# A change to a kernel

A Trainium2 kernel in Tile. Each change is traced through the code before it is run; then its result is given, and at the end why.

## The inputs

From the reference program:

~~~python
D_MODEL = 1024
BATCH = 1
SEQ = 1024
DEPTH = 1
CHUNK = 64
N_META = 16
EPS = 1e-6
ATT_HEADS = 8
ATT_KV_HEADS = 2
ATT_HEAD_DIM = 64
WINDOW = 128
WINDOW_CHUNKS = WINDOW // CHUNK
GLA_HEADS = 4
GLA_DK = 64
GLA_DV = 128
GLA_GATE_RANK = 16
GLA_GATE_TEMP = 16.0
D_FF = 2816
ATT_Q = ATT_HEADS * ATT_HEAD_DIM
ATT_KV = ATT_KV_HEADS * ATT_HEAD_DIM
GLA_QK = GLA_HEADS * GLA_DK
GLA_V = GLA_HEADS * GLA_DV
SPLITS = (ATT_Q, ATT_KV, ATT_KV, GLA_QK, GLA_QK, GLA_V, GLA_V, GLA_GATE_RANK, D_MODEL, D_MODEL)
D_IN = ATT_Q + 2 * ATT_KV + 2 * GLA_QK + 2 * GLA_V + GLA_GATE_RANK + 2 * D_MODEL
kernel_name = "hybrid_swa_sink_alibi_gla_macaron_meta"
_drawn_inputs = setup_inputs
def setup_inputs(seed: int = 0) -> dict:
    key = jax.random.key(seed)
    ks = jax.random.split(key, 24)
    f32 = jnp.float32
    def nrm(k, shape, scale):
        return jax.random.normal(k, shape, f32) * scale
    def gain(k, shape):
        return 1.0 + 0.02 * jax.random.normal(k, shape, f32)
    return {
        "x": nrm(ks[0], (BATCH, SEQ, D_MODEL), 1.0),
        "meta_tokens": nrm(ks[1], (N_META, D_MODEL), 1.0),
        "ffn1_norm": gain(ks[2], (DEPTH, D_MODEL)),
        "ffn1_w_gate": nrm(ks[3], (DEPTH, D_MODEL, D_FF), D_MODEL ** -0.5),
        "ffn1_w_up": nrm(ks[4], (DEPTH, D_MODEL, D_FF), D_MODEL ** -0.5),
        "ffn1_w_down": nrm(ks[5], (DEPTH, D_FF, D_MODEL), D_FF ** -0.5),
        "mix_norm": gain(ks[6], (DEPTH, D_MODEL)),
        "w_in": nrm(ks[7], (DEPTH, D_MODEL, D_IN), D_MODEL ** -0.5),
        "gla_gate_w": nrm(ks[8], (DEPTH, GLA_GATE_RANK, GLA_QK), GLA_GATE_RANK ** -0.5),
        "gla_gate_b": nrm(ks[9], (DEPTH, GLA_QK), 0.1),
        "gla_out_norm": gain(ks[10], (DEPTH, GLA_DV)),
        "att_sinks": nrm(ks[11], (DEPTH, ATT_HEADS), 1.0),
        "w_branch_att": nrm(ks[12], (DEPTH, ATT_Q, D_MODEL), ATT_Q ** -0.5),
        "w_branch_gla": nrm(ks[13], (DEPTH, GLA_V, D_MODEL), GLA_V ** -0.5),
        "w_out": nrm(ks[14], (DEPTH, D_MODEL, D_MODEL), D_MODEL ** -0.5),
        "ffn2_norm": gain(ks[15], (DEPTH, D_MODEL)),
        "ffn2_w_gate": nrm(ks[16], (DEPTH, D_MODEL, D_FF), D_MODEL ** -0.5),
        "ffn2_w_up": nrm(ks[17], (DEPTH, D_MODEL, D_FF), D_MODEL ** -0.5),
        "ffn2_w_down": nrm(ks[18], (DEPTH, D_FF, D_MODEL), D_FF ** -0.5),
        "final_norm": gain(ks[19], (D_MODEL,)),
    }
def setup_inputs(seed=0):
    import zlib
    import numpy as np
    out = dict(_drawn_inputs(seed))
    spreads = {}
    factors = {'ffn1_norm': 5.711,
     'mix_norm': 4.098,
     'gla_gate_b': 3.993,
     'gla_out_norm': 8.0,
     'att_sinks': 64.0,
     'ffn2_norm': 20.742,
     'final_norm': 8.045}
    for name, (base, spread) in spreads.items():
        noise = np.random.default_rng([zlib.crc32(name.encode()), seed]).standard_normal(out[name].shape)
        drawn = base * np.exp(spread * noise) if base else spread * noise
        out[name] = __import__('jax').numpy.asarray(drawn.astype(out[name].dtype))
    for name, factor in factors.items():
        out[name] = (out[name] * factor).astype(out[name].dtype)
    return out
~~~

## The kernel

This version passes the check below. Parts that the changes do not touch are left out, as marked.

~~~python
from contextlib import ExitStack
import concourse.bass as bass
import concourse.tile as tile
from concourse import mybir
from concourse.masks import make_identity
from concourse._compat import with_exitstack
F32 = mybir.dt.float32
F32R = mybir.dt.float32r
BF16 = mybir.dt.bfloat16
U32 = mybir.dt.uint32
I32 = mybir.dt.int32
AF = mybir.ActivationFunctionType
ALU = mybir.AluOpType
PSUM = bass.MemoryType.PSUM
P = 128
# ... lines 16 to 33 left out
):
# ... lines 35 to 85 left out
        def raw(self, views, eng=None):
            pool = self.rs[self.j % len(self.rs)]
            self.j += 1
            raw = pool.tile([P, 1024], F32, tag="raw", name="raw")
# ... lines 90 to 92 left out
        def cut(self, raw, cols=1024, eng=None, pinned=False):
# ... lines 94 to 103 left out
    ALLROWS = slice(0, P)
# ... lines 105 to 113 left out
    NAMES = [n for _, _, n in PRODUCTS]
# ... lines 115 to 120 left out
        return r_main.tile([P, 1024], F32, tag="raw", name="raw")
# ... lines 122 to 129 left out
    class Seven:
# ... lines 131 to 157 left out
        def plain_raw(self, views, raw=None):
# ... lines 159 to 162 left out
        def plain_cut(self, raw, eng=None, whole=True):
# ... lines 164 to 171 left out
        def plain_weights(self, views, raw=None):
# ... lines 173 to 228 left out
        def pump(self):
            free = not self.pending
            if self.pending:
                self.pending.pop(0)()
# ... lines 233 to 331 left out
        def two_features(self, f):
# ... lines 333 to 352 left out
            h0, h1 = slice(0, q), slice(q, 2 * q)
# ... lines 354 to 374 left out
            def between():
                pump()
                if steps:
                    steps.pop(0)()
# ... lines 379 to 425 left out
        def down(self, h_src):
            self.h = [[None] * 2 for _ in range(KT)]
# ... lines 428 to 436 left out
            for step in range(2 * NG):
                half = step % 2
                last = step == 2 * NG - 1
                for i, (r, c) in enumerate(WHERE):
# ... lines 441 to 450 left out
                    w = made.pop(0)
# ... lines 452 to 464 left out
                    if step and i in (1, 4):
                        if step > 1:
                            m, c, x = coming.pop(0)
                            nc.vector.tensor_add(self.h[m][c], self.h[m][c], x)
                        if old and not last:
                            m, c = old.pop(0)
# ... lines 471 to 533 left out
    extra = [ffn1.operand(False, "rawx", F32)[:, 0:1024] for _ in range(2)]
# ... lines 535 to 542 left out
    def warm(n):
        for _ in range(n):
# ... lines 545 to 551 left out
    head_raws = [raw_tile() for _ in range(2)]
# ... lines 553 to 573 left out
        a, to = xt[t][0:w, :], xs[0:w, t:t + 1]
# ... lines 575 to 579 left out
    def turn_x(q, m):
        c, c0, n = CH[q]
        sl = slice(m * P, (m + 1) * P)
# ... lines 583 to 594 left out
    def first_put(q, m, ps):
# ... lines 596 to 598 left out
        g, cols = vec[:, G1 + m:G1 + m + 1], slice(c0, c0 + n)
# ... lines 600 to 614 left out
        raw = s_pool.tile([P, WB], F32, tag="s", name="xr")[:, 0:n]
# ... lines 616 to 690 left out
    def later():
        while behind:
            behind.pop(0)()
# ... lines 694 to 705 left out
    def emptied(f, q):
        return lambda: empty(f, q, done.pop((f, q)))
    def out_of(f, q):
        def go():
            rest = head_out(f, q, done.pop((f, q), None))
# ... lines 711 to 753 left out
    def between(n, k):
        if (n, k) in (("T2", 1), ("T2", 3), ("T1", 2), ("T1", 3)):
            ends.pop(0)()
# ... lines 757 to 766 left out
    wo_dram = {x: dram.tile([4, P, 1024], F32, name=f"wo{x}") for _, x, _ in MIXED}
    FIRST = [NF - LAST + f for f in range(LAST)] + [0]
    gu_dram = {f: {x: dram.tile([P, 1024], F32, name=f"gu{f}{x}") for _, x, _ in MIXED} for f in FIRST}
# ... lines 770 to 813 left out
    class Spare:
# ... lines 815 to 819 left out
        def turn(self, free):
            self.now += 1
            for x in self.lanes:
                if x.job is None and self.jobs and x.at <= self.now:
                    what, of = self.jobs.pop(0)
# ... lines 825 to 845 left out
    sqs = [ffn1.operand(True, "sqs", F32) for _ in range(3)]
# ... lines 847 to 885 left out
        for to, at, n in ((c * 512, 0, 512), (S + 8 * c, 512, NM // 2)):
# ... lines 887 to 898 left out
    for c in range(2):
        if c:
            more_sqs = [ffn1.operand(True, "sq2", F32) for _ in range(2)]
# ... lines 902 to 940 left out
    CH_T = [(0, 512), (512, 256), (768, 272)]
# ... lines 942 to 949 left out
    def run_late():
        while late:
            late.pop(0)()
# ... lines 953 to 992 left out
        raw = wt.raw(cols_view(w_in, C_GL, NM))
# ... lines 994 to 1148 left out
    for m in range(-4, 16, 2):
# ... lines 1150 to 1152 left out
        if m == 10:
            later_parts.rest()
            q_raws = [load_q(i, 0, ttile("qr")) for i in range(4)]
        others = [decay(*x) for x in pieces.pop(0)] if m >= KT else []
        xs = {}
        for i in range(7):
# ... lines 1159 to 1165 left out
            gate_evac(m, i, group.product(i, made.pop(0), g8.tops, cols, 0, m), xs)
            if m == 14 and i > 4:
                first_w.append(wt.cut(first_raws[i - 5]))
            if m < KT:
                later_parts.turn(True)
            for o in others:
                next(o, None)
        group, follow = follow, gate_weights(m + 4) if m + 4 < 16 else None
    manual.__exit__(None, None, None)
    g7.close()
    r1.close()
    wt.ws = [w_main]
    def project_units(views, chunks, evac, raw=None, cut=None, k0=0):
        state = {}
        def unit(c0, n):
            if "w" not in state:
                state["w"] = ktiles(cut or wt.cut(raw or wt.raw(views)))
            wh, wl = state["w"]
            ps = bank("pj")
            turned = [[x[(k + k0) % KT] for k in range(KT)] for x in (wh, wl, u_hi, u_lo)]
            mm(ps[:, 0:n], *turned[0:2], *[[t[:, c0:c0 + n] for t in x] for x in turned[2:4]])
            run_late()
            evac(ps, c0, n)
        return [lambda c=c: unit(*c) for c in chunks]
    right = ExitStack()
    qp = right.enter_context(tc.tile_pool(name="qp", bufs=1, side="right", reuse_waits="tile"))
    mix, att = ExitStack(), ExitStack()
    g_pool = mix.enter_context(tc.tile_pool(name="gp", bufs=3))
    ap_ = att.enter_context(tc.tile_pool(name="att", bufs=1, reuse_waits="tile"))
    MB = 18
    KB = P + MB
    W = 3 * 64 + MB
    qs = [qp.tile([P, 16, 256], F32R, tag="qs", name=f"qs{g}", bufs=2, align_bytes=128) for g in range(2)]
    kh = [ap_.tile([P, 8 * KB], F32R, name=f"kh{g}") for g in range(2)]
    kl = ap_.tile([P, 8 * KB], F32R, name="kl")
    vcat = ap_.tile([P, 8 * KB], F32, name="vcat")
    vz = [ap_.tile([P, 3, 7 * 64], F32R, name=f"vz{i}") for i in range(3)]
    bias = ap_.tile([P, 8, W], F32, name="bias")
    def blocks(t):
        return t.rearrange("p (a b) -> p a b", b=KB)
    zero = sml.tile([P, 64], F32, tag="zero", name="zero", bufs=1)
    nc.gpsimd.memset(zero, 0.0)
    for t in (kh[0], kh[1], kl, vcat):
        nc.gpsimd.tensor_copy(blocks(t)[:, :, NM:MB], zero[:, 0:8 * (MB - NM)].rearrange("p (a b) -> p a b", b=MB - NM))
    for t in vz:
        nc.gpsimd.tensor_copy(t[:, :, 320:384], zero.unsqueeze(1).to_broadcast([P, 3, 64]))
    def build_bias():
        sink = sml.tile([P, 8], F32, tag="sink", name="sink", bufs=1)
        nc.gpsimd.dma_start(out=sink, in_=att_sinks.rearrange("o h -> (o h)").partition_broadcast(P))
        for par in range(2):
            ndi = ap_.tile([P, 512], I32, tag="pt", name="ndi", bufs=6)[:, 0:W]
            nd = ap_.tile([P, 512], F32, tag="pt", name="nd", bufs=6)[:, 0:W]
            nb = P if par == 0 else 64
            nc.gpsimd.memset(ndi[:, nb:nb + MB], 0)
            nc.gpsimd.iota(ndi[:, 0:nb], pattern=[[-1, nb]], base=P, channel_multiplier=1)
            nc.gpsimd.iota(ndi[:, nb + MB:W], pattern=[[-1, W - MB - nb]], base=P - nb, channel_multiplier=1)
            nc.gpsimd.tensor_copy(nd, ndi)
            for c0, n in ((0, nb), (nb + MB, W - MB - nb)):
                nc.gpsimd.tensor_scalar(nd[64:P, c0:c0 + n], nd[64:P, c0:c0 + n], -64.0, None, op0=ALU.add)
            pos = ap_.tile([P, 512], F32, tag="pt", name="pos", bufs=6)[:, 0:W]
            nc.gpsimd.tensor_scalar(pos, nd, 0.0, 2.0, op0=ALU.max, op1=ALU.mult)
            nc.gpsimd.tensor_sub(nd, pos, nd)
            for ga in range(4):
                for hh in range(2):
                    hd, rows = 2 * ga + hh, slice(hh * 64, hh * 64 + 64)
                    b = bias[rows, par * 4 + ga, :]
                    nc.gpsimd.tensor_scalar(b, nd[rows, :], -8.0 * 2.0 ** -(hd + 1), None, op0=ALU.mult)
                    nc.gpsimd.tensor_scalar(b[:, nb + NM:nb + NM + 1], sink[rows, hd:hd + 1], 8.0, None, op0=ALU.mult)
                    nc.gpsimd.memset(b[:, nb + NM + 1:nb + MB], NEG)
    build_bias()
    def ev_k(ps, c0, n):
        fr, p0 = min(n, S - c0) // P, c0 // P
        parts = [(lambda t, p: blocks(t)[p, p0:p0 + fr, MB:KB], lambda p: ps[p, 0:fr * P].rearrange("p (a b) -> p a b", b=P))]
        if c0 + n == T:
            parts.append((lambda t, p: blocks(t)[p, :, 0:NM], lambda p: ps[p, n - NM:n].unsqueeze(1).to_broadcast([p.stop - p.start, 8, NM])))
        lo_, hi_ = slice(0, 64), slice(64, P)
        for dst, src in parts:
            for g, own, other in ((0, lo_, hi_), (1, hi_, lo_)):
                nc.scalar.copy(dst(kh[g], own), src(own))
                nc.scalar.copy(dst(kh[g], other), src(own))
                nc.vector.tensor_sub(dst(kl, own), src(own), dst(kh[g], own).bitcast(F32))
    def ev_v(ps, c0, n):
        fr, p0 = min(n, S - c0) // P, c0 // P
# ... lines 1249 to 1256 stand in the diff
            nc.vector.tensor_sub(qs[g][other, ch, i * 64:i * 64 + 64], src, hi.bitcast(F32))
    firsts = [project_units(None, [CH_T[0], CH_T[2], CH_T[1]], e, cut=w, k0=4) for e, w in zip((ev_k, ev_v), first_w)]
# ... lines 1259 to 1267 stand in the diff
    def values(j):
        b = j * KB
        ps = bank("vt")
        nc.tensor.transpose(ps[:, 0:P], vcat[:, b + MB:b + KB], ident)
        nc.tensor.transpose(ps[0:64 + MB, P:2 * P], vcat[:, b:b + MB + 64], ident)
        last = j == 7
        if not last:
            nc.tensor.transpose(ps[0:64 + MB, 2 * P:3 * P], vcat[:, b + MB + 64:b + KB + MB], ident)
        v = vz[j % 3]
        ne = 1 if last else 2
        def dst(rows, k, n, b0, step):
            return v.rearrange("p k (b d) -> p k b d", d=64)[rows, k:k + n, b0:b0 + step + 1:step, :]
        for rows, k, n in ((slice(0, P), 0, 1), (slice(0, 64 + MB), 1, ne)):
            src = ps[rows, k * P:(k + n) * P].rearrange("p (k b d) -> p k b d", b=2, d=64)
            nc.scalar.copy(dst(rows, k, n, 0, 3), src)
            nc.scalar.copy(dst(rows, k, n, 4, 2), src)
            nc.vector.tensor_sub(dst(rows, k, n, 1, 1), src, dst(rows, k, n, 0, 3).bitcast(F32))
    class Att:
        pass
    def scores(c):
        s = Att()
        j, par = c // 2, c % 2
        if c == 0:
            off, w = 0, 64 + MB
        elif c == 1:
            off, w = 0, KB
        else:
            off, w = ((j - 1) * KB + MB, W) if par == 0 else ((j - 1) * KB + MB + 64, W)
        s.w, s.c = w, c
        mx = sml.tile([P, 4], F32, tag="mx", name="mx")
        sm = sml.tile([P, 4], F32, tag="sm", name="sm")
        s.p = ap_.tile([P, 4, W], F32, tag="p", name="p", bufs=2)
        ps = [bank("sp"), bank("sp")]
        for n, (a, g) in enumerate([(a, g) for a in range(2) for g in range(2)] * 2):
            q = qs[g][:, c, a * P:(a + 1) * P]
            o = ps[g][:, a * 256:a * 256 + w]
            if n < 4:
                nc.tensor.matmul(o, q, kh[g][:, off:off + w], start=(a == 0), stop=False, skip_group_check=True)
            else:
                own = slice(g * 64, g * 64 + 64)
                nc.tensor.matmul(o, q[own], kl[own, off:off + w], start=False, stop=True, skip_group_check=True)
        for g in range(2):
            for a in range(2):
                ga = 2 * g + a
                nc.vector.tensor_tensor_reduce(
                    s.p[:, ga, 0:w], ps[g][:, a * 256:a * 256 + w], bias[:, par * 4 + ga, W - w:W], 1.0, -3.0e38,
                    op0=ALU.add, op1=ALU.max, accum_out=mx[:, ga:ga + 1])
        nc.vector.tensor_scalar(mx, mx, -0.125, None, op0=ALU.mult)
        for ga in range(4):
            s.last = nc.scalar.activation(s.p[:, ga, 0:w], s.p[:, ga, 0:w], AF.Exp, bias=mx[:, ga:ga + 1], scale=0.125, accum_out=sm[:, ga:ga + 1])
        nc.vector.reciprocal(sm, sm)
        for ga in range(4):
            nc.vector.tensor_scalar(s.p[:, ga, 0:w], s.p[:, ga, 0:w], sm[:, ga:ga + 1], None, op0=ALU.mult)
        return s
    def turn(s):
        c = s.c
        j, par = c // 2, c % 2
        if par == 0:
            kinds = ([(0, P, j - 1, 0)] if c else []) + [(s.w - 64 - MB, 64 + MB, j, 1)]
        else:
            kinds = ([(0, 64 + MB, j - 1, 2)] if c > 1 else [(0, MB, 0, 1)]) + [(s.w - P, P, j, 0)]
        s.parts = []
        for off, k, vj, vk in kinds:
            ps = bank("tp")
            for ga in range(4):
                nc.tensor.transpose(ps[0:k, ga * P:(ga + 1) * P], s.p[:, ga, off:off + k], ident)
            hi = ap_.tile([P, 512], F32R, tag="pt", name="pth", bufs=6)[0:k, :]
            lo = ap_.tile([P, 512], F32R, tag="pt", name="ptl", bufs=6)[0:k, :]
            split(hi, lo, ps[0:k, :])
            s.parts.append((hi, lo, vz[vj % 3][0:k, vk, :]))
    def attend(s):
        c = s.c
        po = bank("po")
        for g in range(2):
            ops = []
            for hi, lo, v in s.parts:
                cols = slice(g * 256, g * 256 + 256)
                ops += [(v[:, g * P:(g + 1) * P], hi[:, cols]), (v[:, 256 + g * 64:384 + g * 64], lo[:, cols])]
            for n, (a, b) in enumerate(ops):
                nc.tensor.matmul(po[:, g * 256:(g + 1) * 256], a, b, start=(n == 0), stop=(n == len(ops) - 1))
        t, u = ttile("t"), ttile("u")
        groups = ((0, slice(0, 64), slice(64, P)), (1, slice(64, P), slice(0, 64)))
        for g, own, other in groups:
            cols = slice(g * 256, g * 256 + 256)
            nc.scalar.copy(qs[0][own, c, :], po[own, cols])
            nc.scalar.copy(t[own, 0:256], po[other, cols])
        for g, own, other in groups:
            cols = slice(g * 256, g * 256 + 256)
            nc.vector.tensor_sub(u[own, 0:256], po[own, cols], qs[0][own, c, :].bitcast(F32))
        nc.vector.tensor_add(qs[1][:, c, :], u[:, 0:256], t[:, 0:256])
    slots = []
    for i in range(4):
        us = project_units(cols_view(w_in, C_GV + i * P), CH_T, ev_tok(i))
        slots += [us[0:1], us[1:3]]
    for i in range(1, 4):
        slots += [[u] for u in project_units(cols_view(w_in, C_GR + i * P), CH_FR, ev_keep(gr_dram[i]))]
    class Frames:
        def __init__(self, v):
            self.v = v
        def __getitem__(self, i):
            return self.v[:, i[1].start // 64:i[1].stop // 64, :]
    def branch_weights(state, views, k=4):
        raw = wt.raw(views)
        state["w"] = ktiles(wt.cut(raw, pinned=True), 2 * P, k)
    def branch_units(views, y, m0, load, evac, k=4, state=None):
        state = {} if state is None else state
        def unit(m, c0, n):
            if "w" not in state:
                state["w"] = ktiles(wt.cut(wt.raw(views)), 2 * P, k)
            wh, wl = state["w"]
            l = load(m0 + m, c0, n)
            ps = bank("br")
            mm(ps[:, 0:n], [t[:, m * P:(m + 1) * P] for t in wh], [t[:, m * P:(m + 1) * P] for t in wl],
               [t[:, c0:c0 + n] for t in y[0]], [t[:, c0:c0 + n] for t in y[1]])
            evac(ps, m0 + m, c0, n, l)
        return [lambda m=m, c=c: unit(m, *c) for c in CH_FR for m in range(2)]
    def load_a(m, c0, n):
        g = g_pool.tile([P, 512], F32, tag="g", name="ga")
        nc.sync.dma_start(out=g[:, 0:n], in_=gates[m, :, c0:c0 + n])
        return g[:, 0:n]
    def ev_a(ps, m, c0, n, g):
        nc.vector.tensor_mul(g, ps[:, 0:n], g)
        nc.sync.dma_start(out=gates[m, :, c0:c0 + n], in_=g)
    ya = [[Frames(q[:, :, i * 64:i * 64 + 64]) for i in range(4)] for q in qs]
    fill = []
    for m0 in range(0, KT, 2):
        views = [(slice(g * 64, g * 64 + 64), lambda r: r.rearrange("p (k m) -> p k m", k=4),
                  w_branch_att[g * 256:(g + 1) * 256, m0 * P:(m0 + 2) * P].rearrange("(i d) m -> d i m", d=64)) for g in range(2)]
        fill.append(branch_units(views, ya, m0, load_a, ev_a))
    fill = fill[0][0:2] + fill[1][0:2] + fill[0][2:4] + fill[1][2:4] + fill[2] + fill[3]
    slots += [[fill.pop(0), fill.pop(0)] for _ in range(2)]
    cur = scores(0)
# ... lines 1400 to 1405 stand in the diff
        if c < 15:
            nxt = scores(c + 1)
# ... lines 1408 to 1415 stand in the diff
            u()
        attend(cur)
        cur = nxt
    run_late()
    att.close()
    ybs = ExitStack()
    yb_pool = ybs.enter_context(tc.tile_pool(name="yb", bufs=8))
    gla = ExitStack()
    gp = gla.enter_context(tc.tile_pool(name="gla", bufs=2))
    def gtile(name, dt=F32):
        return gp.tile([P, T], dt, tag="b", name=name)
    ins = {}
    for p in range(2):
        for x, src in (("km", scaled_dram["km"][p]), ("qm", scaled_dram["qm"][p]), ("kd", scaled_dram["kd"][p]),
                       ("v", gv_dram[2 * p]), ("qi", scaled_dram["qi"][p]), ("w", gv_dram[2 * p + 1])):
            ins[x, p] = atile(f"g{x}{p}")
            nc.sync.dma_start(out=ins[x, p][:, 0:S], in_=src)
            if x == "kd":
                nc.sync.dma_start(out=ins[x, p][:, S:T], in_=km_dram[p])
    gvm = [gp.tile([NM, P], F32, name=f"gvm{i}", bufs=1) for i in range(4)]
    for i in range(4):
        nc.sync.dma_start(out=gvm[i], in_=gvm_dram[i])
    tri = gp.tile([P, P], F32, name="tri", bufs=1)
    nc.gpsimd.memset(tri, 1.0)
    nc.gpsimd.affine_select(out=tri, in_=tri, pattern=[[1, P]], compare_op=ALU.is_ge, fill=0.0, base=0, channel_multiplier=-1)
    attb = [[[gp.tile([P, P], F32, name=f"attb{p}{k}{i}", bufs=1) for i in range(2)] for k in range(2)] for p in range(2)]
    for t in [t for a in attb for b in a for t in b]:
        nc.gpsimd.memset(t, 0.0)
    ssq = gp.tile([P, 2, 8, 2], F32, name="ssq", bufs=1)
    yb = [[yb_pool.tile([P, S], F32R, tag="yb", name=f"yb{hl}{i}", align_bytes=128) for i in range(4)] for hl in "hl"]
    def by_pair(t, c0=0, n=P):
        return t[:, 0:S].rearrange("p (a b) -> p a b", b=P)[:, :, c0:c0 + n]
    class Gla:
        def __init__(self, p):
            self.p = p
            self.k, self.q, self.qi, self.kd = [ins[x, p] for x in ("km", "qm", "qi", "kd")]
            self.v = [ins["v", p], ins["w", p]]
            self.dec = dec[p]
        def begin(self):
            p, d = self.p, self.kd
            self.kt = gtile(f"kt{p}")
            pm = bank("km")
            nc.tensor.transpose(pm[0:NM, 0:P], d[:, S:T], ident)
            km = gp.tile([NM, P], F32, tag="km", name="km", bufs=2)
            nc.vector.tensor_copy(km, pm[0:NM, 0:P])
            for c0, n in CH_FR:
                pt = bank("kt")
                for i in range(4):
                    nc.tensor.transpose(pt[:, i * P:(i + 1) * P], d[:, c0 + i * P:c0 + (i + 1) * P], ident)
                nc.scalar.copy(self.kt[:, c0:c0 + n], pt)
            self.km = km
            self.o = [atile(f"o{2 * p + i}") for i in range(2)]
        def state(self):
            p, km = self.p, self.km
            self.st = gp.tile([P, P], F32, tag="st", name="st", bufs=4)
            kv_ps = bank("kv")
            for i in range(2):
                nc.tensor.matmul(kv_ps[i * 64:i * 64 + 64, 0:P], km[:, i * 64:i * 64 + 64], gvm[2 * p + i], start=True, stop=True)
            nc.vector.tensor_copy(self.st, kv_ps[:, 0:P])
        def products(self, j):
            c = j * P
            for i in range(2):
                rows = slice(i * 64, i * 64 + 64)
                ps = bank("at")
                nc.tensor.matmul(ps[:, 0:P], self.k[rows, c:c + P], self.q[rows, c:c + P], start=True, stop=True)
                nc.vector.copy_predicated(attb[self.p][j % 2][i], tri.bitcast(U32), ps[:, 0:P])
        def step(self, j):
            p, c = self.p, j * P
            pos = [bank("go")[:, 0:P] for _ in range(2)]
            for i in range(2):
                nc.tensor.matmul(pos[i], attb[p][j % 2][i], self.v[i][:, c:c + P], start=True, stop=False, skip_group_check=True)
            for i in range(2):
                rows = slice(i * 64, i * 64 + 64)
                nc.tensor.matmul(pos[i], self.qi[rows, c:c + P], self.st[rows, :], start=False, stop=True, skip_group_check=True)
            for i in range(2):
                po = pos[i]
                sq = gp.tile([P, P], F32, tag="sq", name="sq", bufs=2)
                nc.scalar.activation(sq[:, 0:P], po, AF.Square, accum_out=ssq[:, p, j, i:i + 1])
                nc.vector.tensor_copy(self.o[i][:, c:c + P], po)
            if j < 7:
# ... lines 1496 to 1501 left out
        def end(self, c):
            pairs = slice(4 * c, 4 * c + 4)
# ... lines 1504 to 1525 left out
    for _ in range(4):
        fill.pop(0)()
    for g in heads:
        g.state()
    for j in range(8):
# ... lines 1531 to 1533 left out
        if j % 2 == 0 and len(fill) > 4:
            fill.pop(0)()
# ... lines 1536 to 1542 left out
    gla_states = [{} for _ in gla_views]
# ... lines 1544 to 1546 left out
    while fill:
        fill.pop(0)()
# ... lines 1549 to 1642 left out
        to = {"T1": "B11", "T3": "B12", "T2": "B22", "T4": "B21"}[name]
# ... lines 1644 to 1662 left out
    def first_tops(ks):
        for k in ks:
            rescale(k, 0)
        xs = [ffn2.operand(True, "tb") for _ in ks]
# ... lines 1667 to 1685 left out
    for n, (i, k) in enumerate(steps):
        kind, _, name = STEPS[i]
        loads[n + AHEAD]()
        fresh = kind not in banks
        if fresh:
            banks[kind] = [bank(f"p{kind}") for _ in range(4)]
        w, x = cut_w.pop((i, k)), wtop[name, k]
# ... lines 1693 to 1699 left out
        while waiting and (i, k) in ((1, 0), (2, 0)):
            waiting.pop(0)()
# ... lines 1702 to 1732 left out
    def head_product(j, i, ps, first, between={}):
# ... lines 1734 to 1736 left out
        w = head_w.pop((j, i))
# ... lines 1738 to 1889 left out
~~~

## The check

Each version is built for the chip and then run in the instruction-level simulator with its race detector on. The run must end, and the outputs must be finite and agree with the reference within bounds. A version can fail by a data race, a semaphore race, a deadlock, NaN or inf, wrong values, a read of memory that it has not written, or a refusal by the build. The simulator fills memory that was never written with NaN and refuses most reads of bytes that still belong to an earlier tile. Tile gives a tile its slot at its first write; tiles of one tag take their slots in the order in which the code first writes them, while other ready work may be reordered; a deadlock over slots is found when the kernel is built.

## Change 1, to the kernel above

~~~diff
--- before.py
+++ after.py
@@ -1249,8 +1249,9 @@
         nc.vector.tensor_copy(blocks(vcat)[:, p0:p0 + fr, MB:KB], ps[:, 0:fr * P].rearrange("p (a b) -> p a b", b=P))
         if c0 + n == T:
             nc.vector.tensor_copy(blocks(vcat)[:, :, 0:NM], ps[:, n - NM:n].unsqueeze(1).to_broadcast([P, 8, NM]))
-    def put_q(i, c, raw):
-        for g, own, other in ((0, slice(0, 64), slice(64, P)), (1, slice(64, P), slice(0, 64))):
+    def put_q(i, c, raw, groups=(0, 1)):
+        for g in groups:
+            own, other = slice(g * 64, g * 64 + 64), slice(64 - g * 64, P - g * 64)
             ch = slice(c * 8, c * 8 + 8)
             hi, src = qs[g][own, ch, i * 64:i * 64 + 64], raw[own, :].rearrange("p (a b) -> p a b", b=64)
             nc.scalar.copy(hi, src)
@@ -1259,9 +1260,9 @@
     for k in range(4):
         for i, x in enumerate(halves_of(k, 1)):
             nc.sync.dma_start(out=x.bitcast(F32), in_=b12_dram[k, i])
+    firsts[0][0]()
     for i in range(4):
         put_q(i, 0, q_raws[i])
-    firsts[0][0]()
     firsts[1][0]()
     firsts[0][1]()
     firsts[1][1]()
@@ -1400,6 +1401,7 @@
     for u in (firsts[0][2], firsts[1][2]):
         u()
     values(0)
+    q_late = []
     for c in range(16):
         nxt = None
         turn(cur)
@@ -1408,8 +1410,10 @@
         if c < 4:
             q_raws.append(load_q(c, 1, g_pool.tile([P, 512], F32, tag="g", name="qr")))
         if 0 < c < 5:
+            q_late += [(c - 1, 1, q_raws[3 + c], (g,)) for g in range(2)]
+        for _ in range(min(len(q_late), 2 if c == 3 else 1)):
             with tc.issue_after(nxt.last.ins):
-                put_q(c - 1, 1, q_raws[3 + c])
+                put_q(*q_late.pop(0))
         if c % 2 == 0 and c < 14:
             values(c // 2 + 1)
         for u in slots[c]:
~~~

### Trace

1. Hunks in order.
   - Hunk 1: `put_q` gains `groups=(0, 1)` and computes `own, other` from `g`. It touches `qs[g]` and `raw`.
   - Hunk 2: `firsts[0][0]()` moves ahead of the four `put_q(i, 0, q_raws[i])`. It touches bank "pj", `kh` and `kl`.
   - Hunk 3: an empty list `q_late` is created.
   - Hunk 4: each `put_q(c - 1, 1, ...)` becomes two queued entries, one per `g`. Each trip pops one, or two at `c == 3`. It touches `qs[g]` chunks 8 to 15 and the "g" slots holding `q_raws[4..7]`.

2. Hunk 1, slices. For g=0, `own` is 0:64 and `other` is 64:128. For g=1, `own` is 64:128 and `other` is `slice(0, 64)`. These match the old tuples. One call with one `g` writes both partition halves of `qs[g]` at columns `i * 64:i * 64 + 64`: `nc.scalar.copy(hi, src)` fills `own`, and the subtract into `qs[g][other, ch, ...]` fills the rest. It writes nothing of the other `qs` tile. The default argument keeps the early calls whole.

3. Hunk 2. Does the moved unit need anything from `put_q`? Its matmuls take `first_w` and `u_hi`, `u_lo`, and `ev_k` writes `kh` and `kl`. None of these is `qs` or a `q_raws` tile. It also calls `run_late()`, which now drains the list before the `put_q` calls. The entries of `late` are in lines left out, so nothing is claimed about them. `firsts[0][0]` still precedes `firsts[0][1]`, so the cached weights in `state["w"]` are made first.

4. Hunk 4, which entries exist. At c=1 the added pair is `(0, 1, q_raws[4], (0,))` and `(0, 1, q_raws[4], (1,))`. At c=4 it is i=3 with `q_raws[7]`. The load at trip c appends `q_raws[4 + c]`, so `q_raws[7]` arrives at c=3. Every entry refers to a raw that already exists.

5. Draining by hand, as length after adding, then pops:
   - c=0: 0, no pop.
   - c=1: 2, pop (i0,g0), 1 left.
   - c=2: 3, pop (i0,g1), 2 left.
   - c=3: 4, pop (i1,g0) and (i1,g1), 2 left.
   - c=4: 4, pop (i2,g0), 3 left.
   - c=5: pop (i2,g1), 2 left.
   - c=6: pop (i3,g0), 1 left.
   - c=7: pop (i3,g1), 0 left.
   All eight run. The last falls in trip 7, where the old code ended in trip 4.

6. Could holding raws longer block the three "g" slots of `g_pool`? The load of `q_raws[7]` at c=3 needs the slot of `q_raws[4]`, whose last reader was popped at c=2, earlier in the code. That reader waits for the Exp of `scores(3)`, which does not depend on `q_raws[7]`. The `slots` list holds 8 entries for GV, 6 for GR, then the 2 `fill` entries, so `load_a` first takes a "g" tile at c=14, after everything has drained. No cycle forms.

7. Who first reads chunks 8 to 15? `scores(k)` reads `q = qs[g][:, c, a * P:(a + 1) * P]` with its own c equal to k. Trip c calls `nxt = scores(c + 1)`, so chunk 8 is read in trip 7. Within the trip, that call stands before the pop, and the pop is wrapped in `with tc.issue_after(nxt.last.ins)`, which puts it behind an Exp of `scores(8)`.

8. What has been written when `scores(8)` is traced? Pops through c=6 cover i0, i1 and i2 for both groups, and i3 for g=0. The missing entry is (i3,g1): `qs[1][:, 8:16, 192:256]`, on all 128 partitions. `scores(8)` with g=1, a=1 loads `qs[1][:, 8, 128:256]`, including columns 192:256.

9. Does another line fill those bytes? The early `put_q(i, 0, ...)` uses `ch` 0:8. `attend(s)` writes `qs[0][own, c, :]` and `qs[1][:, c, :]` only at its own chunk, and by then only chunks 0 to 6 have been attended. No printed line initialises the upper chunks of `qs`. The dependence Tile records is therefore write-after-read, the write following the matmul; it cannot supply the value. Both the `kh` matmul and the `q[own]` matmul against `kl` read the hole.

10. The other group at this deadline: (i3,g0) is popped in trip 6, one trip before the read, so `qs[0]` chunk 8 is complete. Chunks 9 to 15 are read from trip 8 on, after all pops. The fault is confined to chunk 8, tile `qs[1]`, head columns 192:256.

11. Weighing. The order is fixed by the traced code and further pinned by `issue_after`, so it occurs on every schedule. The bytes belong to the `qs1` slot but have not been written by it, so they are either never written or left over from an earlier tile. The simulator meets this at the matmul's read, before any NaN could reach the softmax or an output. No build refusal, race or slot cycle is found ahead of it. The forecast is a read of unwritten memory in `scores(8)`.

Verdict before the run: it reads memory that it has not written, or goes out of bounds (chance of passing: 3 in 100).

### Result

The version read memory that it had not written, or went out of bounds.

~~~text
RuntimeError: Attempt to read data for sbuf tensor qs1_11304 (id: 1216) accessed memory that's potentially conflicting with
  - x_11131 (line 143, id: 1194)
~~~

## Trying a fix

Steps 5, 8 and 9 of the trace found this fault. The message's `qs1_11304` is the tile `qs[1]`, with its `(i3,g1)` entry missing at `scores(8)`; `x_11131`, made at line 143, is the earlier tile whose bytes still lie in that hole.

~~~diff
--- before.py
+++ after.py
@@ -1412,5 +1412,5 @@
         if 0 < c < 5:
             q_late += [(c - 1, 1, q_raws[3 + c], (g,)) for g in range(2)]
-        for _ in range(min(len(q_late), 2 if c == 3 else 1)):
+        for _ in range(min(len(q_late), 2 if c in (3, 4) else 1)):
             with tc.issue_after(nxt.last.ins):
                 put_q(*q_late.pop(0))
~~~

The pops from trip 1 on are 1, 1, 2, 2, 1, 1, eight in all, so the list is empty after trip 6, before `scores(8)` is called in trip 7. Every entry comes no later than in the failing version, and both entries popped at c=4 use `q_raws[6]`, loaded at c=2, so no "g" slot is held longer. A second fault hidden behind the first, perhaps from the moved `firsts[0][0]()`, remains a small risk. Chance of passing: 94 in 100.

The patched version passed the check.

The run confirms that a second double pop, in trip 4, is enough, and no second fault showed; the patched version was not run on a chip. The patch cures the fault, since all eight writes now precede the read. It gives up part of the spreading: trip 4 carries two entries and trip 7 none. The extra pop could also stand at `c == 2`. The moved `firsts[0][0]()` passed only together with the rest, so no run tested it alone.

## Why change 1 failed

The deciding point is traced order: Tile takes the dependences between accesses to a tile in the order in which the code writes them, so a write that stands after a read becomes a write-after-read and cannot supply the value. Before the change, each whole `put_q(c - 1, 1, ...)` ran in its own trip, 1 to 4, so nothing was outstanding in trip 7.

On a chip (not run) the matmul would take stale bytes as queries of chunk 8 and give wrong scores, so the harm is real by the code.

The trace in hindsight. Steps 5, 7 and 8 decided it, and recounted they hold. The result bears on step 11's open choice between never-written and left-over bytes: the message reports a potential conflict with an earlier tile, which points to left-over bytes. Step 3 left the entries of `late` open because their lines are left out; the patched version passes with that move in place. Step 6 also rests on unseen lines, the length of `CH_FR` and the tiles that `ev_tok` and `ev_keep` use, and the patched version shows no slot deadlock under its own faster draining.

To carry over. When writes made at once are turned into a queue drained over loop trips, count pops per trip and check that each entry leaves before the first read, in traced order, of the bytes that it writes. Include reads made one trip ahead, such as `scores(c + 1)`.
